# A change to a kernel

A Trainium2 kernel in raw Bass. Each change is traced through the code before it is run; then its result is given, and at the end why.

## The inputs

From the reference program:

~~~python
D_MODEL = 1024
BATCH = 1
SEQ = 256
DEPTH = 1
CHUNK = 64
N_META = 16
META_PAD = (CHUNK - N_META % CHUNK) % CHUNK
RMS_EPS = 1e-6
GLA_HEADS = 4
GLA_DK = D_MODEL // 8
GLA_DV = D_MODEL // 4
GLA_GATE_RANK = 16
GLA_GATE_NORM = 16.0
GLA_QK = GLA_HEADS * GLA_DK
GLA_VW = GLA_HEADS * GLA_DV
SSD_D_INNER = 2 * D_MODEL
SSD_HEADDIM = 64
SSD_HEADS = SSD_D_INNER // SSD_HEADDIM
SSD_GROUPS = 4
SSD_HPG = SSD_HEADS // SSD_GROUPS
SSD_STATE = 128
SSD_CONV = 4
SSD_BC = SSD_GROUPS * SSD_STATE
SSD_XBC = SSD_D_INNER + 2 * SSD_BC
PEER_HEADS = 8
PEER_N_KEYS = 128
PEER_N_EXPERTS = PEER_N_KEYS * PEER_N_KEYS
PEER_KEY_DIM = 256
PEER_HALF = PEER_KEY_DIM // 2
PEER_TOPK = 16
PEER_BLOCK = 256
IN_SPLITS = (GLA_QK, GLA_QK, GLA_VW, GLA_VW, GLA_GATE_RANK, SSD_D_INNER, SSD_XBC, SSD_HEADS, D_MODEL, D_MODEL)
IN_WIDTH = GLA_QK * 2 + GLA_VW * 2 + GLA_GATE_RANK + SSD_D_INNER + SSD_XBC + SSD_HEADS + 2 * D_MODEL
DEPTH_2 = 2
N_A_LAYERS = DEPTH_2 // 2
RET_HEADS = 4
def setup_inputs(seed=0):
    out = dict(first_inputs(seed))
    for name, value in second_inputs(seed + 1).items():
        if name != "x":
            out[name + "_2"] = value
    return out
def setup_inputs(seed=0):
    import zlib
    import numpy as np
    out = dict(_drawn_inputs(seed))
    spreads = {}
    factors = {'ret_norm_post_2': 3.301, 'kv_norm_2': 4.5, 'sb_norm_pre_2': 4.268, 'sb_norm_post_2': 4.96}
    for name, (base, spread) in spreads.items():
        noise = np.random.default_rng([zlib.crc32(name.encode()), seed]).standard_normal(out[name].shape)
        drawn = base * np.exp(spread * noise) if base else spread * noise
        out[name] = __import__('jax').numpy.asarray(drawn.astype(out[name].dtype))
    for name, factor in factors.items():
        out[name] = (out[name] * factor).astype(out[name].dtype)
    return out
~~~

## The kernel

This version passes the check below. Parts that the changes do not touch are left out, as marked.

~~~python
import math
from contextlib import ExitStack
import numpy as np
import concourse.bass as bass
from concourse import mybir
F32 = mybir.dt.float32
F32R = mybir.dt.float32r
U32 = mybir.dt.uint32
ALU = mybir.AluOpType
ACT = mybir.ActivationFunctionType
AX = mybir.AxisListType
D = 1024
NM = 16
TX = 256
T = NM + TX
NTOP = 16
EPS = 1e-6
CH = 1024
NR = 4
NS = 5
AHEAD = 4
XW = 8 * T + 8 * TX
# ... lines 23 to 25 left out
P_LNMIX, P_BGATE, P_GLAN, P_CONVW, P_CONVB, P_DTB, P_ALOG, P_SSDN = 0, 8, 12, 14, 110, 134, 135, 136
# ... lines 27 to 35 left out
    at = [8240, 5136]
# ... lines 37 to 66 left out
PEER_END = next(n for n, c in enumerate(chunk_plan()) if c[1] == "ret_w_in_2")
# ... lines 68 to 79 left out
        self.sem, self.count, self.at = sem, 0, {}
    def up(self, *names):
        self.count += 1
        for name in names:
            self.at[name] = self.count
        return self.sem, 1
    def of(self, *names):
        return self.sem, max(self.at[name] for name in names)
    def now(self):
        return self.sem, self.count
class Counted(Signal):
    def of(self, *names):
        return self.sem, max(self.at.get(name, 1) for name in names)
# ... lines 93 to 100 left out
    def wait_ge(self, sem, value):
        if self.seen.get(sem.name, 0) < value:
            self.seen[sem.name] = value
            self.engine.wait_ge(sem, value)
# ... lines 105 to 109 left out
        for step in self.steps:
# ... lines 111 to 114 left out
def order_of_work():
    done = set()
    at = {"split": 0, "next": 0, "limit": PEER_END, "bank": 0, "steps": 1, "banks": (0, 1, 2, 3)}
# ... lines 118 to 152 left out
    def stream_T(what, consumers, evict, kt=8, ready=None):
# ... lines 154 to 174 left out
    def stream_N(what, blocks, kt, evict, ready=None):
# ... lines 176 to 354 left out
    gates, xs = [("gate", f) for f in range(16)], [("x", f) for f in range(16)]
    yield from stream_T("gx", [(xs if which else gates).pop(0) for which in GATES_XS], gate_or_x)
    yield from silu()
    yield from until(("oT", 1, 1))
    yield from stream_T("ya", range(8), plain("ya"))
# ... lines 360 to 380 left out
    last = Strand(y_side(3))
    yield from last.go()
    sides.append(last)
# ... lines 384 to 387 left out
    def mix_side():
        for f in range(4):
            while ("yb", f) not in done:
# ... lines 391 to 393 left out
    def yb(f, i, b):
        yield say("yb_add", f, i, b)
        done.add(("yb", f))
# ... lines 397 to 401 left out
    yield from stream_T("yb", range(8), yb, kt=16, ready=y_ready)
# ... lines 403 to 450 left out
    def unit_used(u):
        last = PEER_END - 1
        return ("used", last - (last - u) % NS) in done
    def slot_free(j):
# ... lines 455 to 460 left out
        if j < TILES + NS:
            return all(unit_used((2 * (j - TILES) + n) % NS) for n in range(2))
        return ("used", PEER_END - 1) in done
    def gather(m):
# ... lines 465 to 467 left out
        j = min(names, key=lambda j: holds.get(j, -1))
        before = holds.get(j)
        slot_of[m], holds[j] = j, m
        return say("gather", m, j, before)
    def peer_side():
# ... lines 473 to 497 left out
        for m in range(256):
            yield say("dot", m)
            group.append(m)
            if m_next == 256 and m >= LAST_WIDE + 3 and m % 2:
                if not fenced:
                    fenced = True
                    yield say("fence", max(x for x, j in slot_of.items() if TILES <= j < TILES + NS))
# ... lines 505 to 529 left out
            if m == LAST_WIDE + 1:
                tile = Strand(finish_tile(0, max(x for x, j in slot_of.items() if j >= TILES + NS)))
# ... lines 532 to 553 left out
    tile = Strand(finish_tile(1, max(x for x, j in slot_of.items() if j >= TILES + NS)))
# ... lines 555 to 628 left out
    def key(f, i, b):
        yield say("key", f, i, b)
# ... lines 631 to 633 left out
    yield from stream_T("key", range(8), key)
    yield from side_all()
    def sb_side():
# ... lines 637 to 642 left out
        gate = Strand(gating())
# ... lines 644 to 651 left out
        for h in range(8):
            def step():
                if h > 4:
                    yield from gate.go()
# ... lines 656 to 676 left out
        for f in range(12):
            while ("sb_gate", f // 2) not in done:
                yield from gate.go()
# ... lines 680 to 683 left out
        while not gate.over:
            yield from gate.go()
            if not gate.over:
# ... lines 687 to 709 left out
def build(nc, stream, par, rows, con1, con2, xin, meta, subk, peer_uv, out):
    ctx = ExitStack()
    with ctx:
# ... lines 713 to 716 left out
        raw = [sb(f"raw{i}", [128, CH]) for i in range(NR)]
        SLAB = sb("SLAB", [128, 2 * NS * CH + 2 * XW])
        slab_at = nc.sbuf_base - 4 * (2 * NS * CH + 2 * XW)
        def in_slab(name, at, n):
            return nc.alloc_sbuf_tensor_at(name, [128, n], F32R, offset=slab_at + 4 * at)
        whi = [in_slab(f"whi{i}", CH * i, CH) for i in range(NS)]
# ... lines 723 to 728 stand in the diff
        AR = sb("AR", [128, ARENA])
        ARR = nc.alloc_sbuf_tensor_at("ARR", [128, ARENA], F32R, offset=nc.sbuf_base - 4 * ARENA)
        ps = [ctx.enter_context(nc.psum_tensor(f"ps{i}", [128, 512], F32)) for i in range(8)]
# ... lines 732 to 735 left out
        def place(name, at, n):
            assert at + n <= ARENA, name
            return AR[:, at:at + n]
# ... lines 739 to 749 left out
        GG = place("GG", 7120, 4 * T).rearrange("p (h t) -> p h t", h=4)
# ... lines 751 to 769 left out
        GA = place("GA", 7120, 2048).rearrange("p (f t) -> p f t", f=8)
        GB = place("GB", 9168, 2048).rearrange("p (f t) -> p f t", f=8)
# ... lines 772 to 775 left out
        CBM = place("CBM", 19408, 512).rearrange("p (b i t) -> p b i t", b=2, i=2)
        M = place("M", 2768, 4096).rearrange("p (b i r t) -> p b i r t", b=2, i=2, r=8)
# ... lines 778 to 783 stand in the diff
        GW = place("GW", 2048, 1024)
        SUBK = place("SUBK", 6144, 2048)
# ... lines 786 to 803 left out
        slots += [SLAB[:, 2 * NS * CH + XW * j + high:2 * NS * CH + XW * j + high + 2048] for j in range(2)]
        slots += [SUBK]
        slots += [SLAB[:, 2048 * j:2048 * j + 2048] for j in range(NS)]
        slots += [SLAB[:, 2 * NS * CH + XW * j:2 * NS * CH + XW * j + 2048] for j in range(2)]
        spare = [(AR, 4096), (AR, 5120), (AR, 20992), (AR, 22016), (AR, 23040), (AR, 24064), (AR, 14848),
                 (SLAB, 2 * NS * CH + high), (SLAB, 2 * NS * CH + high + CH),
                 (SLAB, 2 * NS * CH + XW + high), (SLAB, 2 * NS * CH + XW + high + CH)]
        extra = {i: buf[:, at:at + CH] for i, (buf, at) in zip(EXTRA, spare)}
# ... lines 812 to 827 left out
        KS = place("KS", 4608, 2048).rearrange("p (f t) -> p f t", f=8)
# ... lines 829 to 834 left out
        y_at = [8 * T + TX * f if f < 8 else TX * (f - 8) for f in range(16)]
# ... lines 836 to 838 left out
        RH, SR = SM[:, 20:22], SM[:, 120:122]
# ... lines 840 to 845 left out
        W, X = slice(0, 32), slice(16, T)
        dx, de, dn, ds_, dq, dp = (dts[W, j, :] for j in range(6))
        def wide_home(which, f):
            if which == "ret":
                return XH, XL, ret_at[f]
            return (XH, XL, TX * f) if f < 8 else (*wide_spare, TX * (f - 8))
# ... lines 852 to 869 left out
        def tensor_program(pe, hi, lo, prod, side, act, dve, pool):
# ... lines 871 to 873 left out
            def triple(o, sh, sl, mh, ml, first, last):
                pe.matmul(o, sh, mh, start=first, stop=False)
                pe.matmul(o, sh, ml, start=False, stop=False)
                return pe.matmul(o, sl, mh, start=False, stop=last)
# ... lines 878 to 880 left out
            def features(key, at, stride=TX, xh=XH, xl=XL):
                offset = at if isinstance(at, list) else [at + stride * k for k in range(16)]
                return lambda k, t0, n: (xh[:, offset[k] + t0:offset[k] + t0 + n], xl[:, offset[k] + t0:offset[k] + t0 + n], dve.of((key, k)))
            def from_wide(k, t0, n):
                xh, xl, c = wide_home("sb", k)
                return xh[:, c + t0:c + t0 + n], xl[:, c + t0:c + t0 + n], dve.of(("sb_x", k))
            x = features("turn_x", 0, T)
            moving = {"qkv": x, "g": x, "conv": x, "gx": x, "z": x, "ya": features("o_x", 8 * T), "yb": features("yT", y_at),
                      "out": features("mix", 0, TX, MXH, MXL), "pq": features("h_turn", 0), "rope": features("tile_turn", 0),
# ... lines 890 to 895 stand in the diff
                    return (NM, TX) if 5 <= n < 9 else (0, T)
                if what == "conv":
                    return 0, T
                if what == "gx":
                    return (0, T) if GATES_XS[i - LAST["bc"] - 1] else (NM, TX)
                return 0, TX
            for step, *at in order_of_work():
                if step == "turn_x":
                    k, = at
                    b, f = 4 + k % 4, slice(k * 128, k * 128 + 128)
                    on.wait_ge(*pool.of(("scale", k // 2)))
                    on.wait_ge(*dve.of(("scale", k // 2)))
                    on.wait_ge(*act.of(("scale", k // 2)))
# ... lines 909 to 914 left out
                elif step == "T":
                    what, i, b, k, last, ends = at
                    t0, n = columns_of(what, i)
                    xh, xl, ready = moving[what](k, t0, n)
                    ws = slice(k % 8 * 128, k % 8 * 128 + 128)
                    if k % 8 == 0:
                        on.wait_ge(*lo.of(i))
# ... lines 922 to 928 stand in the diff
                    what, i, b, tt, k, last, ends = at
                    xh, xl, ready = moving[what](k, 128 * tt + (NM if what in ("g", "z") else 0), 128)
                    ws = slice(k % 2 * 512, k % 2 * 512 + 512)
# ... lines 932 to 935 left out
                    m = triple(ps[b][:, :], xh, xl, whi[i % NS][:, ws], wlo[i % NS][:, ws], k == 0, last)
                    if ends:
                        m.then_inc(*prod.up((i, tt)))
# ... lines 939 to 941 left out
                elif step == "gate_sums":
                    on.wait_ge(*act.of("small"))
                    for h in range(4):
                        b = 4 + h
                        bank(b)
                        pe.matmul(ps[b][:, 0:T], PAR[32:48, P_GATE2 + h * 128:P_GATE2 + h * 128 + 128], SMT[32:48, :], start=True,
                                  stop=True).then_inc(*side.up(("gate", h)))
                        free[b] = dve.of(("gate", h))
# ... lines 950 to 963 left out
                elif step == "nat":
                    i, = at
                    c0 = (16, 144, 0)[i]
                    for g in range(3 if i != 1 else 2):
# ... lines 968 to 976 left out
                        m.then_inc(*side.up(("nat", i, g)))
                        free[b] = dve.of(("nat", i, g)) if g == 1 else act.of(("nat", i, g))
                elif step == "gla_state":
# ... lines 980 to 982 left out
                    on.wait_ge(*act.of(("nat", 1, 0)))
                    on.wait_ge(*dve.of(("nat", 1, 1)))
# ... lines 985 to 1027 left out
                elif step == "conv":
                    f, i, b = at
# ... lines 1030 to 1036 stand in the diff
                    on.wait_ge(*act.of(("silu", 19)))
                    bank(b)
# ... lines 1039 to 1082 left out
                elif step == "ssd_y":
# ... lines 1084 to 1087 left out
                        m = pe.matmul(ps[4][:, 64 * r:64 * r + 64], M[:, g % 2, i, r, :], XD[:, i, 64 * r:64 * r + 64], start=True, stop=True)
                    m.then_inc(*side.up(("ssd_y", g, i)))
# ... lines 1090 to 1096 stand in the diff
                elif step == "yT":
                    f, = at
# ... lines 1099 to 1101 left out
                    pe.matmul(ps[b][:, 0:128], Y[:, 0, c], DY[:, g % 2, 0, :], start=True, stop=True)
                    pe.matmul(ps[b][:, 128:256], Y[:, 1, c], DY[:, g % 2, 1, :], start=True, stop=True).then_inc(*side.up(("yT", f)))
# ... lines 1104 to 1110 stand in the diff
                elif step == "h_turn":
                    k, = at
# ... lines 1113 to 1229 left out
                elif step == "sb_feature":
                    k, b = at
# ... lines 1232 to 1238 stand in the diff
                    for i in range(2):
# ... lines 1240 to 1251 left out
                elif step == "sb_scores":
# ... lines 1253 to 1256 left out
                    pe.matmul(ps[b][:, 0:256], KS[:, h, 0:128], QS[:, h, :], start=True, stop=True)
                    bank(b + 1)
                    pe.matmul(ps[b + 1][:, 0:128], KS[:, h, 128:256], QS[:, h, 128:256], start=True,
# ... lines 1260 to 1280 left out
        def scalar_program(a, hi, lo, prod, side, act, dve, pool):
# ... lines 1282 to 1286 left out
            for step, *at in order_of_work():
# ... lines 1288 to 1296 left out
                elif step == "scale":
# ... lines 1298 to 1300 left out
                    a.activation(HX[:, 1, f], HX[:, 1, f], ACT.Copy, scale=ss[:, 1:2]).then_inc(*act.up(("scale", c)))
                elif step == "split":
# ... lines 1303 to 1307 left out
                    if i >= NS:
                        on.wait_ge(*prod.of((i - NS, 1)))
# ... lines 1310 to 1312 left out
                    a.activation(whi[i % NS][:, :], src, ACT.Copy).then_inc(*hi.up(i))
                elif step == "fence":
                    fence = side.of(("sum", at[0]))
                elif step == "turn_x":
# ... lines 1317 to 1319 left out
                    a.activation(XH[:, k * T:k * T + T], ps[4 + k % 4][:, 0:T], ACT.Copy, scale=par_(P_LNMIX + k)).then_inc(*act.up(("turn_x", k)))
                elif step == "qkv":
                    c, i, b = at
                    n = int(c[1:]) if c != "small" else 0
                    on.wait_ge(*prod.of((i, 1)))
                    if c == "small":
                        a.copy(SMT[:, :], ps[b][:, 0:T]).then_inc(*act.up(c))
                    elif c[0] == "k":
                        a.copy(kT[:, n, :], ps[b][:, 0:T]).then_inc(*act.up(c))
                    elif c[0] == "q":
                        a.mul(qT[:, n, :], ps[b][:, 0:TX], 128.0 ** -0.5).then_inc(*act.up(c))
                    else:
                        a.copy(vT[:, n, :], ps[b][:, 0:T]).then_inc(*act.up(c))
                elif step == "gate_soft":
                    on.wait_ge(*dve.of("gate_abs"))
                    a.activation(GE[:, :, :], GE[:, :, :], ACT.Exp, scale=-1.0).then_inc(*act.up())
                    on.wait_ge(*act.now())
                    a.activation(GE[:, :, :], GE[:, :, :], ACT.Ln, bias=1.0).then_inc(*act.up("gate_ln"))
                elif step == "gate_scan":
                    on.wait_ge(*dve.of("gate_scan"))
                    a.activation(GX[:, :, :], GG[:, :, :], ACT.Exp, scale=1.0 / 16).then_inc(*act.up("eG"))
                    a.activation(GE[:, :, :], GG[:, :, :], ACT.Exp, scale=-1.0 / 16).then_inc(*act.up("eGn"))
                elif step == "kd":
                    on.wait_ge(*dve.of("kd_diff"))
                    a.activation(KD[:, :, :], KD[:, :, :], ACT.Exp, scale=1.0 / 16).then_inc(*act.up("kd_exp"))
                elif step == "dt_exp":
                    on.wait_ge(*dve.of("dt_abs"))
                    a.activation(de, de, ACT.Exp, scale=-1.0).then_inc(*act.up("dt_exp"))
# ... lines 1348 to 1353 left out
                elif step == "g":
                    blk, tt, i, b = at
                    on.wait_ge(*prod.of((i, tt)))
                    a.activation(SG[:, tt, blk * 512:blk * 512 + 512], ps[b][:, :], ACT.Silu).then_inc(*act.up(("g", blk, tt)))
                elif step == "nat":
                    i, = at
                    for g in (0, 2) if i != 1 else (0,):
                        on.wait_ge(*side.of(("nat", i, g)))
                        a.copy(vN[:, i, 0:512] if g == 0 else kdN[:, i // 2, :], ps[4 + g][:, :]).then_inc(*act.up(("nat", i, g)))
                elif step == "gla_state":
                    i, hp = at
                    if i == 2:
                        on.wait_ge(*side.of(("gla_state", i, hp)))
                        a.copy(SGLA[:, 2 * hp:2 * hp + 2, :], ps[7][:, :].rearrange("p (h v) -> p h v", h=2)).then_inc(*act.up(("gla_state", i, hp)))
                elif step == "att":
# ... lines 1369 to 1372 left out
                    a.copy(attS[TOP, i, :, :], full[TOP, :, :]).then_inc(*act.up())
                    a.copy(attS[LOW, i, :, 64:128], full[LOW, :, 64:128]).then_inc(*act.up(("att", i)))
# ... lines 1375 to 1387 left out
                elif step == "oT":
                    i, g = at
                    on.wait_ge(*side.of(("oT", i, g)))
                    a.activation(XH[:, 8 * T:].rearrange("p (j g t) -> p j g t", g=2, t=TX)[:, :, g, 128 * i:128 * i + 128],
                                 ps[4 + 3 * g][:, :].rearrange("p (j t) -> p j t", j=4), ACT.Copy,
                                 scale=par_(P_GLAN + g)).then_inc(*act.up(("oT", i, g)))
                elif step == "conv":
                    f, i, b = at
                    dst = XSG[:, (f // 4) % 2, f % 4, :] if f < 16 else BT[:, f - 16, :] if f < 20 else CT[:, f - 20, :]
                    on.wait_ge(*prod.of((i, 1)))
# ... lines 1398 to 1401 left out
                    a.activation(dst, ps[b][:, 0:T], ACT.Identity, bias=par_(P_CONVB + f), scale=par_(P_CONVW + 4 * f + 3)).then_inc(
                        *act.up(("conv", f)))
                elif step == "silu":
                    f, = at
                    dst = XSG[:, (f // 4) % 2, f % 4, :] if f < 16 else BT[:, f - 16, :] if f < 20 else CT[:, f - 20, :]
                    on.wait_ge(*dve.of(("conv", f)))
# ... lines 1408 to 1416 stand in the diff
                    on.wait_ge(*dve.of(("oT", 1, 1)))
                    a.copy(BN[:, i, :], ps[4 + (1, 2, 0)[i]][:, :]).then_inc(*act.up(("bn", i)))
                elif step == "cb":
# ... lines 1420 to 1424 left out
                    a.copy(cbm[0:64, :, :], halves[0:64, :, :]).then_inc(*act.up())
                    a.copy(cbm[64:128, :, 64:128], halves[64:128, :, 64:128]).then_inc(*act.up(("cb", g)))
                elif step == "abs":
# ... lines 1428 to 1430 left out
                    for r in range(4 * half, 4 * half + 4):
                        m = M[:, g % 2, i, r, :]
                        a.activation(m, m, ACT.Abs, bias=STN[:, i, 8 * g + r:8 * g + r + 1], scale=-1.0).then_inc(*act.up())
                elif step == "decay_exp":
                    g, = at
                    on.wait_ge(*act.now())
                    a.activation(M[:, g % 2, :, :, :], M[:, g % 2, :, :, :], ACT.Exp, scale=-1.0).then_inc(*act.up(("decay_exp", g)))
                elif step == "ssd_state":
# ... lines 1439 to 1442 left out
                    a.copy(SS[:, :], ps[6][:, :]).then_inc(*act.up(("ssd_state", g)))
                elif step == "z_silu":
                    blk, tt, i, b = at
                    on.wait_ge(*prod.of((i, tt)))
# ... lines 1447 to 1456 left out
                elif step == "yT":
                    f, = at
                    on.wait_ge(*side.of(("yT", f)))
                    on.wait_ge(*prod.of((LAST["z"] if f >= 8 else LAST["ya"], 1)))
                    a.activation(XH[:, y_at[f]:y_at[f] + TX], ps[4 + f % 4][:, 0:TX], ACT.Copy, scale=par_(P_SSDN + f)).then_inc(*act.up(("yT", f)))
                elif step == "mix":
                    f, = at
                    on.wait_ge(*dve.of(("yb", f)))
                    a.activation(MXH[:, TX * f:TX * f + TX], GA[:, f, :], ACT.Copy, scale=0.5).then_inc(*act.up(("mix", f)))
# ... lines 1466 to 1470 left out
                elif step == "h_turn":
                    k, = at
                    on.wait_ge(*side.of(("h_turn", k)))
                    on.wait_ge(*prod.of((LAST["yb"], 1)))
                    a.activation(XH[:, TX * k:TX * k + TX], ps[k % 4 + 4 * (1 - k // 4)][:, 0:TX], ACT.Copy,
                                 scale=par_(P_FFN + k)).then_inc(*act.up(("h_turn", k)))
# ... lines 1477 to 1482 left out
                elif step == "pq":
                    f, i, b = at
                    on.wait_ge(*prod.of((i, 1)))
                    if f >= 4:
                        on.wait_ge(*side.of(("scores", f // 2 * 2 - 3)))
                    a.copy(QT[:, f // 2 % 2, f % 2, :], ps[b][:, 0:TX]).then_inc(*act.up(("pq", f)))
                elif step == "scores":
# ... lines 1490 to 1493 left out
                    for i in range(2):
                        a.activation(S[i][:, f0:f0 + n, :],
                                     ps[b][:, 256 * i + 128 * j0:256 * i + 128 * (j0 + n)].rearrange("p (f k) -> p f k", f=n),
                                     ACT.Copy, scale=SM[:, 24 + i:25 + i]).then_inc(*act.up(*[("scores", f) for f in range(f0, f0 + n)]))
# ... lines 1498 to 1504 left out
                elif step == "gelu":
                    i, c = picks_of(at)
                    on.wait_ge(*dve.of(("dot", at[-1])))
                    a.activation(CC[:, i, c], AV[:, i, c], ACT.Gelu_apprx_tanh, scale=SM[:, 24 + i:25 + i]).then_inc(*act.up(("gelu", at[0])))
                elif step == "sum":
                    m, group = at
                    if group is not None:
# ... lines 1512 to 1515 left out
                        a.activation(DG[:, m % 4, :], ident, ACT.Copy, scale=CC[:, i, c:c + 1]).then_inc(*act.up(("diagonal", m)))
                elif step == "tile_turn":
# ... lines 1518 to 1520 left out
                    a.activation(XH[:, TX * k:TX * k + TX], ps[4 + k if k < 4 else k - 4][:, 0:TX], ACT.Copy,
                                 scale=SM[:, 32 + k:33 + k]).then_inc(*act.up(("tile_turn", k)))
# ... lines 1523 to 1536 left out
                elif step == "rx":
                    f, i, b = at
                    j = 2 * (f // 2 % 2) + f % 2
                    on.wait_ge(*prod.of((i, 1)))
                    if f >= 4:
                        on.wait_ge(*dve.of(("rope", f // 2 - 2)))
                    a.copy(RX[:, j, :], ps[b][:, 0:TX]).then_inc(*act.up(("rx", f)))
                elif step == "vg":
                    blk, tt, i, b = at
                    on.wait_ge(*prod.of((i, tt)))
                    on.wait_ge(*dve.of("roots_kept"))
                    if blk < 4:
                        a.activation(VN[:, tt, 512 * blk:512 * blk + 512], ps[b][:, :], ACT.Copy,
                                     scale=SR[:, tt:tt + 1]).then_inc(*act.up(("vg", blk, tt)))
                    else:
                        a.activation(SGR[:, tt, 512 * (blk - 4):512 * (blk - 4) + 512], ps[b][:, :], ACT.Silu,
                                     scale=SR[:, tt:tt + 1]).then_inc(*act.up(("vg", blk, tt)))
                elif step == "ret_rows":
# ... lines 1555 to 1557 left out
                    a.copy(ON[:, i, 512 * h:512 * h + 512], ps[6 + i][:, :]).then_inc(*act.up(("ret_rows", h, i)))
                elif step == "ret_root":
                    root("ret", SM[:, 16:24])
                elif step == "ret_gate":
                    h, = at
                    on.wait_ge(*dve.of("ret_bias"))
                    for i in range(2):
                        n, o = 2 * h + i, ON[:, i, 512 * h:512 * h + 512]
                        on.wait_ge(*act.of(("ret_rows", h, i)))
                        a.activation(o, o, ACT.Identity, bias=SM[:, 112 + n:113 + n], scale=SM[:, 16 + n:17 + n]).then_inc(
                            *act.up(("ret_gate", h, i)))
                elif step in ("ret_x", "sb_x"):
# ... lines 1570 to 1572 left out
                    if step == "ret_x" and f >= 8:
                        on.wait_ge(*prod.of((LAST["vg"], 1)))
                    elif step == "sb_x" and f < 8:
                        on.wait_ge(*prod.of((LAST["v2"], 1)))
# ... lines 1577 to 1582 left out
                elif step in ("y1", "y2"):
                    blk, tt, i, b = at
                    c = 24 + 2 * blk + tt
                    on.wait_ge(*prod.of((i, tt)))
# ... lines 1587 to 1590 left out
                elif step == "y_home":
                    k, b = at
                    on.wait_ge(*side.of(("y_home", k)))
                    on.wait_ge(*prod.of((LAST["y1"], 1)))
                    a.activation(XH[:, TX * k:TX * k + TX], ps[b][:, 0:256], ACT.Copy, scale=par_(P_KVN + k)).then_inc(*act.up(("xkv", k)))
                elif step == "sb_feature":
                    k, b = at
                    on.wait_ge(*dve.of(("xkv", k)))
                    a.activation(XH[:, 8 * TX + TX * k:8 * TX + TX * k + TX], ps[b][:, 0:256], ACT.Copy,
                                 scale=par_(P_SBN + k)).then_inc(*act.up(("xsb", k)))
                elif step == "ret_post":
                    for half in range(2):
                        for i in range(2):
                            c = 20 + 2 * half + i
                            on.wait_ge(*dve.of(("ret_post", half, i)))
                            on.wait_ge(*act.now())
# ... lines 1607 to 1616 stand in the diff
                    on.wait_ge(*dve.of("spread_roots"))
                    a.activation(VN[:, tt, 512 * blk:512 * blk + 512], ps[b][:, :], ACT.Copy, scale=RH[:, tt:tt + 1]).then_inc(
                        *act.up(("v2", blk, tt)))
                elif step == "sg":
                    blk, tt, i, b = at
                    on.wait_ge(*prod.of((i, tt)))
                    a.activation(SGR[:, tt, 512 * blk:512 * blk + 512], ps[b][:, :], ACT.Silu, scale=RH[:, tt:tt + 1]).then_inc(
# ... lines 1624 to 1637 left out
                elif step == "sb_out":
                    h, = at
                    on.wait_ge(*side.of(("sb_out", h)))
                    a.copy(ON[:, :, 256 * h:256 * h + 256], ps[4 + 2 * (h % 2)][:, :].rearrange("p (i c) -> p i c", i=2)).then_inc(
# ... lines 1642 to 1644 left out
        def vector_program(v, hi, lo, prod, side, act, dve, pool):
# ... lines 1646 to 1662 left out
            def diagonals(name, dst, scale):
                on.wait_ge(*dve.now())
                v.tensor_scalar(dst[:, 0, :], ident, scale[:, 0:1], None, ALU.mult).then_inc(*dve.up())
                v.tensor_scalar(dst[:, 1, :], ident, scale[:, 1:2], None, ALU.mult).then_inc(*dve.up(name))
# ... lines 1667 to 1677 left out
            def pairs(name, i, h, c):
# ... lines 1679 to 1691 left out
                v.tensor_reduce(SEL[:, :, c], eq, AX.X, ALU.add).then_inc(*dve.up())
# ... lines 1693 to 1695 left out
            for step, *at in order_of_work():
# ... lines 1697 to 1703 left out
                elif step == "scale":
# ... lines 1705 to 1707 left out
                    v.tensor_scalar(HX[:, 0, f], HX[:, 0, f], ss[:, 0:1], None, ALU.mult).then_inc(*dve.up(("scale", c)))
                elif step == "split":
# ... lines 1710 to 1712 left out
                    v.tensor_tensor(wlo[i % NS][:, :], src, whi[i % NS][:, :].bitcast(F32), ALU.subtract).then_inc(*lo.up(i))
                elif step == "turn_x":
# ... lines 1715 to 1717 left out
                    v.scalar_tensor_tensor(XL[:, t], ps[4 + k % 4][:, 0:T], par_(P_LNMIX + k), XH[:, t].bitcast(F32), ALU.mult,
                                           ALU.subtract).then_inc(*dve.up(("turn_x", k)))
                elif step == "gate_sums":
                    for h in range(4):
                        on.wait_ge(*side.of(("gate", h)))
                        v.tensor_scalar(GX[:, h, :], ps[4 + h][:, 0:T], par_(P_BGATE + h), None, ALU.add).then_inc(*dve.up(("gate", h)))
# ... lines 1724 to 1732 left out
                elif step == "kd_diff":
                    on.wait_ge(*dve.now())
                    v.tensor_tensor(KD[:, :, 0:16], GG[:, :, 15:16].broadcast_to([128, 4, 16]), GG[:, :, 0:16], ALU.subtract).then_inc(*dve.up())
                    for h in range(4):
                        gx = GG[:, h, 16:T].rearrange("p (c t) -> p c t", c=4)
                        v.tensor_tensor(KD[:, h, 16:T].rearrange("p (c t) -> p c t", c=4), gx[:, :, 63:64].broadcast_to([128, 4, 64]), gx,
# ... lines 1739 to 1809 left out
                elif step == "nat":
                    i, = at
                    on.wait_ge(*side.of(("nat", i, 1)))
                    v.tensor_copy(vN[:, i, 512:1024], ps[5][:, :]).then_inc(*dve.up(("nat", i, 1)))
# ... lines 1814 to 1822 left out
                elif step == "qS":
                    on.wait_ge(*act.of("q3", "eG"))
                    on.wait_ge(*side.of(("nat", 1, 1)))
                    v.tensor_tensor(chunked(qS[:, :, :], 0), chunked(qT[:, :, :], 0), chunked(GX[:, :, X], 0), ALU.mult).then_inc(*dve.up())
                    v.tensor_tensor(qE1[:, :, :, :], chunked(qT[:, :, :], 1), chunked(GX[:, :, X], 1), ALU.mult).then_inc(*dve.up("qE1"))
                elif step == "kEn":
                    on.wait_ge(*act.of("eGn"))
                    v.tensor_tensor(kEn[:, :, :], kT[:, :, X], GE[:, :, X], ALU.mult).then_inc(*dve.up())
                elif step == "qEn":
                    v.tensor_tensor(qEn[:, :, :], qT[:, :, :], GE[:, :, X], ALU.mult).then_inc(*dve.up())
                elif step == "kE":
                    v.tensor_tensor(kE[:, :, :], kT[:, :, X], GX[:, :, X], ALU.mult).then_inc(*dve.up("kE"))
                elif step == "qS1":
                    on.wait_ge(*dve.of("qE1"))
                    v.tensor_tensor(chunked(qS[:, :, :], 1), qE1[:, :, :, :],
                                    chunked(GX[:, :, X], 0)[:, :, :, 63:64].broadcast_to([128, 4, 2, 64]), ALU.mult).then_inc(*dve.up("qS1"))
# ... lines 1839 to 1857 left out
                elif step == "oT":
# ... lines 1859 to 1861 left out
                    v.scalar_tensor_tensor(place_of(XL), ps[4 + 3 * g][:, :].rearrange("p (j t) -> p j t", j=4), par_(P_GLAN + g),
                                           place_of(XH).bitcast(F32), ALU.mult, ALU.subtract).then_inc(
                                               *dve.up(("oT", i, g), *[("o_x", k) for k in range(8)]))
                elif step == "conv":
# ... lines 1866 to 1868 left out
                    for j in range(3):
                        n = 3 - j
# ... lines 1871 to 1876 stand in the diff
                    g, i = at
                    m = M[:, g % 2, i, :, :]
# ... lines 1879 to 1919 left out
                    v.tensor_tensor(yg, yg, ps[4][:, :], ALU.add).then_inc(*dve.up(("ssd_y", g, i)))
                elif step == "ya":
# ... lines 1922 to 1928 stand in the diff
                    on.wait_ge(*act.of(("z_silu", blk, tt)))
                    on.wait_ge(*dve.of(("ssd_y", blk, tt)))
# ... lines 1931 to 1938 left out
                elif step == "yT":
                    f, = at
                    t = slice(y_at[f], y_at[f] + TX)
                    on.wait_ge(*act.of(("yT", f)))
                    v.scalar_tensor_tensor(XL[:, t], ps[4 + f % 4][:, 0:TX], par_(P_SSDN + f), XH[:, t].bitcast(F32), ALU.mult,
                                           ALU.subtract).then_inc(*dve.up(("yT", f)))
                elif step == "yb_add":
# ... lines 1946 to 1952 stand in the diff
                    f, = at
                    t = slice(TX * f, TX * f + TX)
                    on.wait_ge(*act.of(("mix", f)))
                    v.scalar_tensor_tensor(MXL[:, t], GA[:, f, :], 0.5, MXH[:, t].bitcast(F32), ALU.mult, ALU.subtract).then_inc(
                        *dve.up(("mix", f)))
                elif step == "out_add":
                    blk, tt, i, b = at
                    h = H[:, tt, 512 * blk:512 * blk + 512]
                    on.wait_ge(*prod.of((i, tt)))
                    on.wait_ge(s_h, 16)
                    v.tensor_tensor(h, h, ps[b][:, :], ALU.add).then_inc(*dve.up(("out_add", blk, tt)))
                elif step == "h_turn":
# ... lines 1965 to 1967 left out
                    v.scalar_tensor_tensor(XL[:, t], ps[k % 4 + 4 * (1 - k // 4)][:, 0:TX], par_(P_FFN + k), XH[:, t].bitcast(F32), ALU.mult,
# ... lines 1969 to 2046 left out
                elif step == "tile_turn":
# ... lines 2048 to 2050 left out
                    v.scalar_tensor_tensor(XL[:, t], ps[4 + k if k < 4 else k - 4][:, 0:TX], SM[:, 32 + k:33 + k], XH[:, t].bitcast(F32),
# ... lines 2052 to 2148 left out
                elif step == "y_home":
# ... lines 2150 to 2152 left out
                    v.scalar_tensor_tensor(XL[:, t], ps[b][:, 0:256], par_(P_KVN + k), XH[:, t].bitcast(F32), ALU.mult, ALU.subtract).then_inc(
                        *dve.up(("xkv", k)))
                elif step == "sb_feature":
# ... lines 2156 to 2158 left out
                    v.scalar_tensor_tensor(XL[:, t], ps[b][:, 0:256], par_(P_SBN + k), XH[:, t].bitcast(F32), ALU.mult, ALU.subtract).then_inc(
                        *dve.up(("xsb", k)))
                elif step == "ret_post":
# ... lines 2162 to 2165 left out
                            v.scalar_tensor_tensor(H[:, i, c], YR[:, i, c], SM[:, 24 + i:25 + i], H[:, i, c], ALU.mult, ALU.add).then_inc(
                                *dve.up(("ret_post", half, i)))
# ... lines 2168 to 2173 stand in the diff
                    on.wait_ge(*act.of("h2_squares"))
                    v.memset(J2[:, 0:128], 1.0).then_inc(*dve.up("root_ones"))
                    on.wait_ge(*side.of("spread_roots"))
                    v.tensor_copy(RB, ps[6][:, 0:256]).then_inc(*dve.up("spread_roots"))
                elif step == "query_scale":
                    f, i, b = at
                    on.wait_ge(*prod.of((i, 1)))
                    on.wait_ge(*dve.of("spread_roots"))
                    v.scalar_tensor_tensor(QS[:, f, :], ps[b][:, 0:TX], 128.0 ** -0.5, RB, ALU.mult, ALU.mult).then_inc(*dve.up(("query", f)))
# ... lines 2183 to 2189 stand in the diff
                    h, = at
                    b, u, w = 4 + 2 * (h % 2), UU[:, h % 2, 0:384], WW[:, h % 2, 0:384]
# ... lines 2192 to 2224 left out
        def pool_program(g, hi, lo, prod, side, act, dve, pool):
            on = Passed(g)
            uses = {}
            for step, *at in order_of_work():
                if step == "begin":
                    g.memset(HX[:, 2, :], 0.0).then_inc(*pool.up("meta_zero"))
                elif step == "scale":
                    c, = at
                    if c < 4:
                        f = slice(256 * c, 256 * c + 256)
                        on.wait_ge(*dve.of(("root", "x")))
                        g.tensor_scalar(HX[0:16, 2, f], HX[0:16, 2, f], ss[0:16, 2:3], None, ALU.mult).then_inc(*pool.up(("scale", c)))
                elif step == "gather":
# ... lines 2238 to 2242 left out
                    elif j < EARLY:
                        on.wait_ge(*(dve.of("rows_weighted") if j == 6 else dve.of(("root", "h"))))
                        on.wait_ge(*prod.of((LAST["out"], 1)))
# ... lines 2246 to 2249 left out
                    elif j < TILES + NS:
                        units = [2 * (j - TILES) + n for n in range(2)]
                        on.wait_ge(*prod.of(*[(PEER_END - 1 - (PEER_END - 1 - u) % NS, 1) for u in units]))
                    else:
                        on.wait_ge(*prod.of((PEER_END - 1, 1)))
                    uses[j] = uses.get(j, 0) + 1
                    g.indirect_dma_start(slots[j], None, peer_uv, bass.IndirectOffsetOnAxis(ap=IDX[:, i, c:c + 1], axis=0)).then_inc(s_uv[j], 16)
        def sync_program(sp, hi, lo, prod, side, act, dve, pool):
# ... lines 2258 to 2267 left out
            for step, *at in order_of_work():
# ... lines 2269 to 2281 left out
                elif step == "extra":
                    i, = at
                    on.wait_ge(*prod.of((LAST["yb"], 1)))
# ... lines 2285 to 2303 left out
                elif step == "gain_in":
                    on.wait_ge(*dve.of(("yb", 7)))
# ... lines 2306 to 2352 left out
def lay_stream(inp):
# ... lines 2354 to 2362 left out
    out = np.zeros((len(chunks), 128, CH), np.float32)
    for n, (kind, name, c0, kk, k) in enumerate(chunks):
        width, rows = (128, 1024) if kind == "T" else (512, 256)
        tile = mats[name][kk * rows:kk * rows + rows, c0:c0 + width]
        out[n] = tile.reshape(rows // 128, 128, width).transpose(1, 0, 2).reshape(128, CH)
# ... lines 2368 to 2411 left out
        at = E_RET + 384 * h
# ... lines 2413 to 2445 left out
~~~

## The check

Each version is built for the chip and then run in the instruction-level simulator with its race detector on. The run must end, and the outputs must be finite and agree with the reference within bounds. A version can fail by a data race, a semaphore race, a deadlock, NaN or inf, wrong values, a read of memory that it has not written, or a refusal by the build. The simulator fills memory that was never written with NaN and refuses most reads of bytes that still belong to an earlier tile.

## Change 1, to the kernel above

~~~diff
--- before.py
+++ after.py
@@ -723,6 +723,7 @@
         wlo = [in_slab(f"wlo{i}", CH * (NS + i), CH) for i in range(NS)]
         XH = in_slab("XH", 2 * NS * CH, XW)
         XL = in_slab("XL", 2 * NS * CH + XW, XW)
+        XHL = in_slab("XHL", 2 * NS * CH, 2 * XW).rearrange("p (a c) -> p a c", a=2)
         C1 = sb("C1", [128, NC1])
         PAR = sb("PAR", [128, NPAR])
         SM = sb("SM", [128, 512])
@@ -778,6 +779,7 @@
         SS = place("SS", 19920, 512)
         IN = place("IN", 20432, 512)
         ZS = place("ZS", 20944, 1024).rearrange("p (b c) -> p b c", b=2)
+        HALF = place("HALF", 512, 256)
         DY = place("DY", 0, 512).rearrange("p (b i c) -> p b i c", b=2, i=2)
         H = place("H", 25600, 2048).rearrange("p (i d) -> p i d", i=2)
         MXH, MXL = ARR[:, 16848:16848 + 2048], ARR[:, 16848 + 2048:16848 + 4096]
@@ -890,6 +892,8 @@
                       "vg": features("tile_turn", 0), "y1": features("ret_x", ret_at), "key": features("xkv", 0),
                       "query": features("xsb", 8 * TX), "v2": features("xkv", 0), "sg": features("xsb", 8 * TX), "y2": from_wide}
             consumer = {}
+            side_by_side = {"gx": [T * k + NM for k in range(8)], "ya": [8 * T + TX * k for k in range(8)], "yb": y_at,
+                            "key": [TX * k for k in range(8)]}
             def columns_of(what, i):
                 n = i - LAST["small"]
                 if what == "qkv":
@@ -922,7 +926,16 @@
                     if k == 0:
                         bank(b)
                     on.wait_ge(*ready)
-                    m = triple(ps[b][:, 0:n], whi[i % NS][:, ws], wlo[i % NS][:, ws], xh, xl, k == 0, last)
+                    if what in side_by_side and n == TX:
+                        c = side_by_side[what][k]
+                        wide = XHL[:, :, c:c + TX]
+                        if k:
+                            pe.matmul(ps[b][:, 0:TX], wlo[i % NS][:, ws], xh, start=False, stop=False)
+                        m = pe.matmul(ps[b][:, :], whi[i % NS][:, ws], wide, start=k == 0, stop=last)
+                        if k == 0:
+                            pe.matmul(ps[b][:, 0:TX], wlo[i % NS][:, ws], xh, start=False, stop=False)
+                    else:
+                        m = triple(ps[b][:, 0:n], whi[i % NS][:, ws], wlo[i % NS][:, ws], xh, xl, k == 0, last)
                     if ends:
                         m.then_inc(*prod.up((i, 1)))
                 elif step == "N":
@@ -1030,7 +1043,7 @@
                     free[b] = dve.of(("conv", f))
                 elif step == "gate":
                     f, i, b = at
-                    free[b] = act.of(("gate", f))
+                    free[b] = dve.of(("gate_sum", f))
                 elif step == "bn":
                     i, = at
                     b, c0 = 4 + (1, 2, 0)[i], (16, 144, 0)[i]
@@ -1090,7 +1103,7 @@
                     free[4] = dve.of(("ssd_y", g, i))
                 elif step == "ya":
                     f, i, b = at
-                    free[b] = dve.of(("ya", f))
+                    free[b] = dve.of(("ya_sum", f))
                 elif step == "z_silu":
                     blk, tt, i, b = at
                     free[b] = act.of(("z_silu", blk, tt))
@@ -1104,7 +1117,7 @@
                     free[b] = dve.of(("yT", f))
                 elif step == "yb_add":
                     f, i, b = at
-                    free[b] = dve.of(("yb_gate", f))
+                    free[b] = dve.of(("yb_sum", f))
                 elif step == "out_add":
                     blk, tt, i, b = at
                     free[b] = dve.of(("out_add", blk, tt))
@@ -1232,7 +1245,7 @@
                     free[b] = dve.of(("xsb", k))
                 elif step == "key":
                     f, i, b = at
-                    free[b] = act.of(("key", f))
+                    free[b] = dve.of(("key", f))
                 elif step == "spread_roots":
                     on.wait_ge(*dve.of("root_ones"))
                     bank(6)
@@ -1408,9 +1421,9 @@
                     a.activation(dst, dst, ACT.Silu).then_inc(*act.up(("silu", f)))
                 elif step == "gate":
                     f, i, b = at
-                    on.wait_ge(*prod.of((i, 1)))
-                    on.wait_ge(*dve.of(("nat", 1, 1)))
-                    a.activation((GA if f < 8 else GB)[:, f % 8, :], ps[b][:, 0:TX], ACT.Tanh, scale=0.5).then_inc(*act.up(("gate", f)))
+                    on.wait_ge(*dve.of(("gate_sum", f)))
+                    gate = (GA if f < 8 else GB)[:, f % 8, :]
+                    a.activation(gate, gate, ACT.Tanh, scale=0.5).then_inc(*act.up(("gate", f)))
                 elif step == "bn":
                     i, = at
                     on.wait_ge(*side.of(("bn", i)))
@@ -1607,10 +1620,6 @@
                             a.activation(J2, H[:, i, 512 * half:512 * half + 512], ACT.Square,
                                          accum_out=SM[:, c:c + 1]).then_inc(*act.up("h2_squares"))
                     root("h2", RH)
-                elif step == "key":
-                    f, i, b = at
-                    on.wait_ge(*prod.of((i, 1)))
-                    a.copy(KS[:, f, :], ps[b][:, 0:TX]).then_inc(*act.up(("key", f)))
                 elif step == "v2_copy":
                     blk, tt, i, b = at
                     on.wait_ge(*prod.of((i, tt)))
@@ -1871,6 +1880,11 @@
                         on.wait_ge(*dve.now())
                         v.scalar_tensor_tensor(dst[:, n:T], ps[b][:, 0:T - n], par_(P_CONVW + 4 * f + j), dst[:, n:T], ALU.mult,
                                                ALU.add).then_inc(*dve.up(("conv", f)))
+                elif step == "gate":
+                    f, i, b = at
+                    on.wait_ge(*prod.of((i, 1)))
+                    on.wait_ge(*act.of("eGn"))
+                    v.tensor_reduce((GA if f < 8 else GB)[:, f % 8, :], ps[b][:, :].rearrange("p (a t) -> p t a", a=2), AX.X, ALU.add).then_inc(*dve.up(("gate_sum", f)))
                 elif step == "cbm_zero":
                     v.memset(CBM[:, :, :, :], 0.0).then_inc(*dve.up("cbm_zero"))
                 elif step == "decay_cb":
@@ -1922,7 +1936,10 @@
                     f, i, b = at
                     on.wait_ge(*prod.of((i, 1)))
                     on.wait_ge(*act.of(("gate", f)))
-                    v.scalar_tensor_tensor(GA[:, f, :], GA[:, f, :], 1.0, ps[b][:, 0:TX], ALU.add, ALU.mult).then_inc(*dve.up(("ya", f)))
+                    on.wait_ge(*dve.now())
+                    v.tensor_reduce(HALF, ps[b][:, :].rearrange("p (a t) -> p t a", a=2), AX.X, ALU.add).then_inc(*dve.up(("ya_sum", f)))
+                    on.wait_ge(*dve.now())
+                    v.scalar_tensor_tensor(GA[:, f, :], GA[:, f, :], 1.0, HALF, ALU.add, ALU.mult).then_inc(*dve.up(("ya", f)))
                 elif step == "z":
                     blk, tt = at
                     yg = Y[:, tt, 512 * blk:512 * blk + 512]
@@ -1946,7 +1963,10 @@
                     f, i, b = at
                     on.wait_ge(*prod.of((i, 1)))
                     on.wait_ge(*act.of(("gate", 8 + f)))
-                    v.scalar_tensor_tensor(GB[:, f, :], GB[:, f, :], 1.0, ps[b][:, 0:TX], ALU.add, ALU.mult).then_inc(*dve.up(("yb_gate", f)))
+                    on.wait_ge(*dve.now())
+                    v.tensor_reduce(HALF, ps[b][:, :].rearrange("p (a t) -> p t a", a=2), AX.X, ALU.add).then_inc(*dve.up(("yb_sum", f)))
+                    on.wait_ge(*dve.now())
+                    v.scalar_tensor_tensor(GB[:, f, :], GB[:, f, :], 1.0, HALF, ALU.add, ALU.mult).then_inc(*dve.up(("yb_gate", f)))
                     on.wait_ge(*dve.now())
                     v.tensor_tensor(GA[:, f, :], GA[:, f, :], GB[:, f, :], ALU.add).then_inc(*dve.up(("yb", f)))
                 elif step == "mix":
@@ -2168,6 +2188,10 @@
                     on.wait_ge(*act.of("h2_squares"))
                     v.tensor_tensor(RH, RH, SM[:, 22:24], ALU.add).then_inc(*dve.up())
                     root("h2", RH, D)
+                elif step == "key":
+                    f, i, b = at
+                    on.wait_ge(*prod.of((i, 1)))
+                    v.tensor_reduce(KS[:, f, :], ps[b][:, :].rearrange("p (a t) -> p t a", a=2), AX.X, ALU.add).then_inc(*dve.up(("key", f)))
                 elif step == "spread_roots":
                     on.wait_ge(*side.of(("y_home", 7)))
                     diagonals("root_diagonals", DN, RH)
@@ -2183,7 +2207,7 @@
                 elif step == "two_keys":
                     h, = at
                     ks = KS[:, h:h + 2, :]
-                    on.wait_ge(*act.of(("key", h + 1)))
+                    on.wait_ge(*dve.of(("key", h + 1)))
                     on.wait_ge(*dve.of("spread_roots"))
                     v.tensor_tensor(ks, ks, RB.unsqueeze(1).broadcast_to([128, 2, 256]), ALU.mult).then_inc(*dve.up(("two_keys", h)))
                 elif step == "sb_scores":
~~~

### Trace

1. Hunks in order.
- `XHL`: an F32R alias at `2 * NS * CH`, length `2 * XW`, viewed `[128, 2, XW]` over XH and XL.
- `HALF`: `AR[:, 512:768]`.
- `side_by_side`: column offsets for gx, ya, yb, key.
- Step "T": for those streams with `n == TX`, `triple` becomes a wide matmul into `ps[b][:, :]` and a narrow one into `ps[b][:, 0:TX]`; `m` carries `prod`.
- `free[b]` for gate, ya, yb_add, key now names `dve.of(("gate_sum"|"ya_sum"|"yb_sum"|"key", f))`.
- ScalarE "gate": Tanh in place on GA/GB after `gate_sum`; the waits on `prod` and `dve.of(("nat", 1, 1))` go.
- ScalarE "key" removed with its `prod` wait.
- VectorE "gate": new `tensor_reduce` from `ps[b]` into GA/GB.
- VectorE "ya" and "yb_add": reduce into HALF, then multiply.
- VectorE "key": reduce into KS.
- "two_keys" waits on `dve.of(("key", h + 1))`.

2. Geometry. XW = 8·272 + 8·256 = 4224, 2·NS·CH = 10240, so XHL ends at 18688, the width of SLAB. `wide` is `[128, 2, 256]` with an outer step of 4224 elements inside one partition row, which fits 16 bits. The output is 512 fp32 columns, one bank, the limit that the Trainium skill, PSUM — Partial Sum Buffer, gives for one matmul. Offsets: gx `T*k + NM` equals `features("turn_x", 0, T)` with t0 = NM (k=0: 16, k=7: 1920). ya runs 2176 to 3968, ending at 4224. yb uses `y_at[k]` with t0 = 0, key `TX*k`. gx chunks returning `(0, T)` have n = 272 and keep `triple`. Each offset agrees with `moving`.

3. Readiness of `wide`. `ready` is the VectorE signal on the XL write, and that write waits on the ScalarE XH write (for yT, `on.wait_ge(*act.of(("yT", f)))`). Both halves are covered. The reads go under the name XHL while writers use XH and XL; the bytes are the same and the semaphore orders them.

4. Accumulation. k=0: the wide matmul with `start=True` clears the bank's written-bits and writes all 512 columns (whi·xh, whi·xl); the narrow one then adds wlo·xh into 0:256. k=3: narrow, then wide, both add. k=7 (k=15 for yb): narrow, then wide with `stop=last`. Only one start per group, and it covers every column. `m` is the wide matmul, last issued when k>0. Could `ends` fall on k=0, leaving the trailing narrow matmul unsignalled? Chunks hold 8 k-steps, and `ends` is read as k%8 = 7; the lines that set it are left out. The Trainium skill, TensorE: Matmul & The Clock Gate, states that matmuls complete in program order, so the signal on `m` covers the group. The halves summed give the same three products as `triple`.

5. The reduces. `"p (a t) -> p t a"` with `AX.X` sums the two halves into `[128, 256]`. One PSUM input, fp32 SBUF output: legal for VectorE. After the reduce no engine reads the bank in ya and yb_add, as the multiply reads HALF; ScalarE no longer touches PSUM in gate or key. So each new `free[b]` names the sole reader, and each name is raised by a new `dve.up`.

6. The gate write moves to VectorE. GA = 7120..9168, GB = 9168..11216, over GG = 7120..8208 and whatever follows. Does the reduce overwrite bytes that another engine still reads? ScalarE reads GG in "eG" and "eGn"; `on.wait_ge(*act.of("eGn"))` closes both, the count of eGn being the later. VectorE reads GG in "kd_diff", and reads GX, GE, qT, kT in "qS", "kEn", "kE": the same engine, earlier in its queue. The dropped wait on `dve.of(("nat", 1, 1))` stood for a VectorE copy that itself waited on `side.of(("nat", 1, 1))`, so TensorE's "nat" reads were finished. That step has `on.wait_ge(*side.of(("nat", i, 1)))` on the VectorE queue, and "qS" repeats it; if "nat" precedes "gate" in the order, as the old ScalarE wait suggests, the VectorE sequencer has passed that wait before the reduce. TensorE readers stay covered.

7. Same-engine ordering of that write. The gate reduce has no `dve.now()`. Is an earlier VectorE access to 7120..11216 left unsignalled? The last printed ones are "kd_diff" and possibly "qS" to "qS1". `prod.of((i, 1))` of a gx chunk follows TensorE steps that wait on VectorE results: the conv banks are freed by `dve.of(("conv", f))`, and VectorE "conv" runs `on.wait_ge(*dve.now())` in every trip. gx comes after bc (`i - LAST["bc"] - 1`), so such waits lie between, provided the gla steps come before some conv step. A ScalarE access after "eGn", `kd_exp` on KD, is consumed by VectorE before the wait of step 6. The placements of GX, GE, KD, kEn are left out. No printed line opens a hazard.

8. Tanh in place. It waits on `gate_sum` f, and ya and yb_add wait on `act.of(("gate", f))` and `("gate", 8 + f)`. Write, read and overwrite are chained. No cycle forms: VectorE "gate" waits on `prod` and an early ScalarE count; TensorE waits on `gate_sum` only for bank reuse.

9. HALF. Each trip: `dve.now()`, reduce writes all 256 columns, `dve.now()`, multiply reads. The first wait orders it after the previous trip's read, the second closes the read-after-write. Does 512..768 overlap a live buffer? DY ends at 512, GW starts at 2048, M at 2768. ya follows `until(("oT", 1, 1))`, so gla work is done; the last y side overlaps the yb stream. HX may sit low in the arena but is consumed at "turn_x". The places of Y, XD, BN, STN, SG and `dts` are left out; the printed places show no overlap.

10. KS = 4608..6656, now written by VectorE with only the `prod` wait. Earlier ScalarE accesses to those bytes lost their queue order. `prod` of a key chunk follows `dve.of(("xkv", k))`, behind `act.up(("xkv", k))`, so ScalarE work up to "y_home" is covered by count. ScalarE "ret_post" precedes and reads H, writes J2 and SM; "sb_feature" touches XH. An earlier VectorE read there, for example YR in "ret_post", is covered because VectorE itself waits on `act.of("h2_squares")` before "key", and ScalarE raises that after waiting on `dve.of(("ret_post", half, i))`. "two_keys" h waits on `dve.of(("key", h + 1))`, a count above key h, which closes the same-engine read. `side_all()` follows the key stream; a wait on an earlier instruction of the same queue cannot hang.

11. Weighing. Shapes, flags, names and bank releases close on printed lines. Two items rest partly on places left out: HALF at 512..768 against live SSD buffers, and the VectorE write of GA/GB over gla scratch. The riskiest access is the gate reduce, closed by `on.wait_ge(*act.of("eGn"))`, the `side.of(("nat", i, 1))` wait on the same queue and the `dve.now()` waits of "conv". A data race there is possible but not shown. The forecast is a pass.

Verdict before the run: it passes the check (chance of passing: 62 in 100).

### Result

The version read memory that it had not written, or went out of bounds.

~~~text
RuntimeError: Attempt to read data for sbuf tensor XHL_61 (id: 23) accessed memory that's potentially conflicting with
  - XH_59 (line 721, 
~~~

## Trying a fix

The message, cut after "line 721,", refuses a read made under the name `XHL_61` because its bytes conflict with `XH_59`. Change 1 made `XHL` a third allocation at `2 * NS * CH`, width 8448, over `XH` (4224) and `XL` (4224). Every producer, such as ScalarE "turn_x" and VectorE "turn_x", still writes under `XH` or `XL`. The `wide` operand of step "T" is the first read under `XHL`, so its bytes belong to other tensors. Step 3 trusted the semaphores, but ownership follows the allocation. The repair must give producers and both kinds of matmul one allocation. Making `XH` and `XL` slices of it does so at the declaration, leaving every access line alone; `XL` would meet the same refusal and is mended too. `HALF` and `KS` are slices of `AR`, so they lack this slip.

~~~diff
--- before.py
+++ after.py
@@ -722,7 +722,7 @@
         whi = [in_slab(f"whi{i}", CH * i, CH) for i in range(NS)]
         wlo = [in_slab(f"wlo{i}", CH * (NS + i), CH) for i in range(NS)]
-        XH = in_slab("XH", 2 * NS * CH, XW)
-        XL = in_slab("XL", 2 * NS * CH + XW, XW)
-        XHL = in_slab("XHL", 2 * NS * CH, 2 * XW).rearrange("p (a c) -> p a c", a=2)
+        XHXL = in_slab("XHXL", 2 * NS * CH, 2 * XW)
+        XH, XL = XHXL[:, 0:XW], XHXL[:, XW:2 * XW]
+        XHL = XHXL[:, :].rearrange("p (a c) -> p a c", a=2)
         C1 = sb("C1", [128, NC1])
         PAR = sb("PAR", [128, NPAR])
~~~

Writes through `XH` and `XL` and reads through `XHL` now name one tensor with unchanged addresses, so the refusal should go. `MXH` and `MXL` are already such slices and serve the same helpers, so the views should build. No space is added. Risks are an ownership test that takes the whole span between the two halves, where `SLAB` slots are written, and hidden faults in the placement of `HALF` or the gate reduce. A pass is more likely than not. Chance of passing: 72 in 100.

The patched version passed the check.

The pass confirms that the refusal came from separate allocations. Addresses, instructions and waits are unchanged, so the patch only quiets the check; the program does the same as before, and the patched version was not run on a chip. Nothing is given up. "Every producer" reaches past the print: some writers stand in left-out lines, and the gathers also write bytes there through `SLAB` slots. No printed line shows another place to mend.

## Why change 1 failed

The rule comes from the check's description and the message: most reads of bytes that still belong to another tensor are refused, this matmul's among them, whatever semaphore orders them. Before the change, the printed feature reads used `XH` and `XL`, the names that wrote those bytes. The data was never at risk in the order shown: `on.wait_ge(*ready)` places the read after both halves are written. Only the checker objects; on a chip, not run.

The trace in hindsight. Step 3 reached the place and dismissed it: "The reads go under the name XHL while writers use XH and XL; the bytes are the same and the semaphore orders them." It assumed that ordering is the only condition on a read. The body of `in_slab` shows that each call allocates a separately named tensor, unlike `place`, which returns a slice of `AR`. Listing the printed writers of `XHL` before its first read gives none, which points to this refusal whatever the schedule.

Step 11 therefore ranked the wrong access first; the gate reduce and `HALF` are untouched by the patch and stand in the patched version, which passed. The geometry of step 2 (4224, 10240, 18688, offsets 16 to 1920) recounts correctly.

To carry over. When a change adds a newly named allocation over bytes that other tensors already occupy, find a write under that name before its first read; if only the other names write there, the simulator refuses most such reads even though semaphores order them.
